# A change to a kernel

A Trainium2 kernel in raw Bass. Each change is traced through the code before it is run; then its result is given, and at the end why.

## The inputs

From the reference program:

~~~python
D_MODEL = 1024
BATCH = 1
SEQ = 2048
DEPTH = 1
DEC_BATCH = 1
DEC_SEQ = 64
PAST_LEN = 512
CHUNK = 64
N_HEADS = 8
HEAD_DIM = 64
ATTN_DIM = N_HEADS * HEAD_DIM
CONV_DIM = D_MODEL - ATTN_DIM
CONV_GROUPS = 8
CONV_W = 3
D_FF = 4 * D_MODEL
Q_BLOCK = 128
EPS = 1e-6
NEG_INF = -1e30
PROJ_DIM = 3 * ATTN_DIM + N_HEADS + 3 * CONV_DIM
kernel_name = "hymba_fox_shortconv_streaming_step"
_drawn_inputs = setup_inputs
def setup_inputs(seed: int = 0) -> dict:
    key = jax.random.key(seed)
    ks = jax.random.split(key, 24)
    f32 = jnp.float32
    nrm = lambda k, s, sc: jax.random.normal(k, s, f32) * sc
    gain = lambda k, s: 1.0 + 0.05 * jax.random.normal(k, s, f32)
    return {
        "x_prompt": nrm(ks[0], (BATCH, SEQ, D_MODEL), 1.0),
        "x_sample": nrm(ks[1], (DEC_BATCH, DEC_SEQ, D_MODEL), 1.0),
        "cache_k": nrm(ks[2], (DEPTH, DEC_BATCH, PAST_LEN, N_HEADS, HEAD_DIM), 1.0),
        "cache_v": nrm(ks[3], (DEPTH, DEC_BATCH, PAST_LEN, N_HEADS, HEAD_DIM), 1.0),
        "cache_logf": jax.nn.log_sigmoid(jax.random.uniform(ks[4], (DEPTH, DEC_BATCH, PAST_LEN, N_HEADS), f32, 1.0, 5.0)
                                          + jax.random.normal(ks[5], (DEPTH, DEC_BATCH, PAST_LEN, N_HEADS), f32)),
        "state_conv": nrm(ks[6], (DEPTH, DEC_BATCH, CONV_W - 1, CONV_DIM), 1.0),
        "g_pre_mix": gain(ks[7], (DEPTH, D_MODEL)),
        "w_in": nrm(ks[8], (DEPTH, D_MODEL, PROJ_DIM), D_MODEL ** -0.5),
        "b_f": jax.random.uniform(ks[9], (DEPTH, N_HEADS), f32, 1.0, 5.0),
        "conv_w": nrm(ks[10], (DEPTH, CONV_W, CONV_DIM), CONV_W ** -0.5),
        "g_attn_out": gain(ks[11], (DEPTH, ATTN_DIM)),
        "g_conv_out": gain(ks[12], (DEPTH, CONV_DIM)),
        "w_o": nrm(ks[13], (DEPTH, D_MODEL, D_MODEL), D_MODEL ** -0.5),
        "g_post_mix": gain(ks[14], (DEPTH, D_MODEL)),
        "g_pre_mlp": gain(ks[15], (DEPTH, D_MODEL)),
        "w_up": nrm(ks[16], (DEPTH, D_MODEL, D_FF), D_MODEL ** -0.5),
        "w_down": nrm(ks[17], (DEPTH, D_FF, D_MODEL), D_FF ** -0.5),
        "g_post_mlp": gain(ks[18], (DEPTH, D_MODEL)),
    }
def setup_inputs(seed=0):
    import zlib
    import numpy as np
    out = dict(_drawn_inputs(seed))
    spreads = {}
    factors = {}
    for name, (base, spread) in spreads.items():
        noise = np.random.default_rng([zlib.crc32(name.encode()), seed]).standard_normal(out[name].shape)
        drawn = base * np.exp(spread * noise) if base else spread * noise
        out[name] = __import__('jax').numpy.asarray(drawn.astype(out[name].dtype))
    for name, factor in factors.items():
        out[name] = (out[name] * factor).astype(out[name].dtype)
    return out
~~~

## The kernel

This version passes the check below. Parts that the changes do not touch are left out, as marked.

~~~python
import concourse.bass as bass
from concourse import mybir
from contextlib import ExitStack
import math
F32 = mybir.dt.float32
F32R = mybir.dt.float32r
ALU = mybir.AluOpType
ACT = mybir.ActivationFunctionType
AX = mybir.AxisListType
P = 128
D = 1024
SEQ = 2048
# ... lines 13 to 15 left out
HEADS = 8
HD = 64
# ... lines 18 to 24 left out
KB = D // P
# ... lines 26 to 29 left out
CJ = CD // P
# ... lines 31 to 39 left out
FIRST = [g[0] * P for g in GROUPS]
WIDE = [(ROWS if g == 2 else FIRST[g + 1]) - FIRST[g] for g in range(3)]
CW = [w // 2 for w in WIDE]
# ... lines 43 to 46 left out
W_SLOTS = 5
class Prefetch:
    def __init__(self, nc, ctx, sem):
        def region(name, size):
            base = nc.sbuf_base
            ctx.enter_context(nc.sbuf_tensor(name, [P, size // 4], F32))
# ... lines 53 to 56 left out
        at = self.rows_at
# ... lines 58 to 71 left out
        self.gains = ctx.enter_context(nc.sbuf_tensor("mix_gains", [P, KB], F32))
def load_queries_keys(sp, dr, head, q_hi, q_lo, k_hl, loaded):
    lines = bass.ds(head * HD, HD)
    for half in range(2):
# ... lines 76 to 87 left out
def project_inputs(nc, io, dr, sem, ident, pre):
    ctx = ExitStack()
    with ctx:
        def sb(name, shape, dt=F32):
            return ctx.enter_context(nc.sbuf_tensor(name, shape, dt))
# ... lines 93 to 97 left out
        w_raw = nc.alloc_sbuf_tensor_at("w_raw", [P, 2, KB, P], F32, offset=pre.tail_at)
        w_hi = sb("w_hi", [P, W_SLOTS, KB, P], F32R)
        w_lo = sb("w_lo", [P, W_SLOTS, KB, P], F32R)
# ... lines 101 to 126 left out
        before = sb("before", [P, LB, HEADS])
# ... lines 128 to 134 left out
        bank = [ctx.enter_context(nc.psum_tensor(f"proj{i}", [P, 512], F32)) for i in range(4)]
        h_bank = [ctx.enter_context(nc.psum_tensor(f"turn{i}", [P, 512], F32)) for i in range(2)]
        side = [ctx.enter_context(nc.psum_tensor(f"side{i}", [P, 512], F32)) for i in range(2)]
# ... lines 138 to 146 left out
        w_loaded = [sem(f"w_loaded{i}") for i in range(2)]
        w_hi_done, w_lo_done = sem("w_hi_done"), sem("w_lo_done")
# ... lines 149 to 167 left out
        blank = sem("blank")
# ... lines 169 to 257 left out
        def _(sp):
# ... lines 259 to 267 left out
            def store_q(g, j, n):
                done = 2 * (CJ * g + j) + n + 1
                rows, cols = slice(j * P, (j + 1) * P), slice(FIRST[g] + n * CW[g], FIRST[g] + (n + 1) * CW[g])
# ... lines 271 to 274 left out
            def store_k(g, j, n):
                done = 2 * (CJ * g + j) + n + 1
                rows, cols = slice(j * P, (j + 1) * P), slice(FIRST[g] + n * CW[g], FIRST[g] + (n + 1) * CW[g])
# ... lines 278 to 299 left out
            def store_conv(g, j):
                sp.wait_ge(conv_done, 2 * (CJ * g + j + 1))
                rows = slice(j * P, (j + 1) * P)
# ... lines 303 to 351 left out
            weights, rows = 5, 8
# ... lines 353 to 608 left out
        def _(dve):
# ... lines 610 to 615 left out
            def normalise(t):
                n = rows_of(t)
                place = x_in[0:n, t % 4, :]
# ... lines 619 to 726 left out
            def cumulate():
# ... lines 728 to 734 left out
                dve.scalar_tensor_tensor(ncum[:, :], side[SIDE_SUM % 2][:, 0:LB * HEADS], -1.0, before[:, :, :].rearrange("p a h -> p (a h)"),
                                         ALU.mult, ALU.subtract).then_inc(ncum_done, 1)
# ... lines 737 to 743 left out
            dve.tensor_tensor(wf[:, :, HEADS:], wf_raw[:, :, :], wf[:, :, 0:HEADS].bitcast(F32), ALU.subtract).then_inc(wf_done, 1)
# ... lines 745 to 807 left out
        def _(pe):
# ... lines 809 to 819 left out
            def multiply(g, p, n):
                u, i = unit(g, p, n), weight_of(g, p)
                out = take_bank(u)
                pe.wait_ge(w_lo_done, i + 1)
# ... lines 824 to 836 left out
            def value(g, i):
                u, t = unit(g, V_AT, i), GROUPS[g][i]
                out, n = take_bank(u), rows_of(t)
                pe.wait_ge(w_lo_done, WEIGHTS * g + 3 * CJ)
# ... lines 841 to 908 left out
            pe.transpose(side[0][:, 0:24], par_rows[:, :], ident[0:24, 0:24]).then_inc(side_done, 1)
            forget_rows(0)
            for g in range(3):
                for p in range(PLACES):
# ... lines 913 to 916 left out
                    if p == V_AT:
                        for i in range(len(GROUPS[g])):
                            value(g, i)
                            if i == 0 and t is not None:
# ... lines 921 to 923 left out
                    elif not (g == 0 and p < 2):
                        for n in range(2):
# ... lines 926 to 928 left out
                            if n == 0 and t is not None:
# ... lines 930 to 940 left out
            pe.transpose(out[0:4 * CJ, 0:P], tails[:, :, :].rearrange("p a j -> p (a j)"), ident[:, :]).then_inc(side_done, 1)
S_BANKS, T_BANKS, O_BANKS = 3, 3, 2
P_BUFS = 4
# ... lines 944 to 950 stand in the diff
        self.k, self.head, self.g, self.par = k, head, g, head % 2
        self.extra = g == EXTRA
        self.tiles = [QT] if self.extra else list(range(4 * g, 4 * g + 4))
        self.n = len(self.tiles)
        self.rows = slice(SEQ, ROWS) if self.extra else slice(4 * g * P, 4 * g * P + 4 * P)
        self.wide = P if self.extra else 512
        self.set = 0 if self.extra else g % 2
        self.before = None
# ... lines 959 to 961 left out
    def __init__(self, kind, group, at, tile=None, n=None, col=None, width=None, blocks=None, cols=None, turn=None, first=False, last=False):
        self.kind, self.group, self.at, self.par, self.g = kind, group, at, group.par, group.g
# ... lines 964 to 967 left out
def attention_steps():
# ... lines 969 to 972 left out
    for head in range(HEADS):
        for g in GROUP_ORDER:
            q = Group(len(groups), head, g)
            same = [p for p in groups if p.set == q.set and not (q.extra and p.head == head)]
# ... lines 977 to 983 left out
                    q.scores.append(step("S", q, tile=tile, n=n, col=col, width=width, last=n == len(pieces) - 1))
# ... lines 985 to 1001 left out
def attention_order(groups):
# ... lines 1003 to 1007 left out
    def end(engine, x):
# ... lines 1009 to 1041 left out
    while True:
        chosen = None
        for engine, kinds in FIRST_CHOICE.items():
# ... lines 1045 to 1051 left out
        if chosen is None:
            return queues
        start, engine, _, x = chosen
# ... lines 1055 to 1063 left out
def attend(nc, dr, sem, ident, pre, spent, front, block):
    ctx = ExitStack()
    with ctx:
        def sb(name, shape, dt=F32):
            return ctx.enter_context(nc.sbuf_tensor(name, shape, dt))
# ... lines 1069 to 1074 left out
        assert nc.sbuf_base == front.early_at + AXIS_BYTES
        nck = [pre.nck, sb("nck1", [P, LKEYS])]
        assert nc.sbuf_base >= front.early_end and nc.sbuf_base == front.rows_at
        sets = [sb("scores_a", [P, 4 * 1536]), sb("scores_b", [P, 4 * 2048])]
# ... lines 1079 to 1087 stand in the diff
        nmax = sb("nmax", [P, QM])
        total = sb("total", [P, QM])
        rtotal = sb("rtotal", [P, 2, 32])
        rtotal_t = sb("rtotal_t", [P, 2, 32])
        s_bank = [ctx.enter_context(nc.psum_tensor(f"s_bank{i}", [P, 512], F32)) for i in range(S_BANKS)]
        t_bank = [ctx.enter_context(nc.psum_tensor(f"t_bank{i}", [P, 512], F32)) for i in range(T_BANKS)]
        o_bank = [ctx.enter_context(nc.psum_tensor(f"o_bank{i}", [P, 512], F32)) for i in range(O_BANKS)]
        blank, recip_blank = sem("att_blank"), sem("recip_blank")
# ... lines 1096 to 1102 left out
        lo_done = sem("lo_done")
        used = sem("used")
        o_taken = sem("o_taken")
        added = sem("added")
# ... lines 1107 to 1112 stand in the diff
        final = {q.g: q for q in groups if q.head == HEADS - 1}
        last_turns = final[3].turns
        ALL_TAKEN = groups[-1].scores[-1].at + 1
        ALL_TURNED = groups[-1].turns[-1].at + 1
# ... lines 1117 to 1120 left out
            g, i = tile // 4, tile % 4
            pitch = 512 * (g + 1)
            return sets[g % 2][:, i * pitch:i * pitch + (tile + 1) * P]
        def loaded(head, first, fetched, each):
# ... lines 1125 to 1130 stand in the diff
        def wide(q):
            return q.rows.stop - q.rows.start
        @block.sync
        def _(sp):
            def store_scales(q):
                line = dr["rtotal"][q.head:q.head + 1, q.rows]
                pieces = line.rearrange("o (c b r) -> (o b) c r", c=q.n, r=32)
                sp.wait_ge(recip_done, q.k + 1)
                for b in range(wide(q) // (32 * q.n)):
                    sp.dma_start(pieces[b], rtotal_t[32 * b:32 * b + q.n, q.k % 2, :]).then_inc(rtotal_stored, 16)
            def load_scales(q):
                sp.wait_ge(rtotal_stored, 16 * q.stores)
# ... lines 1143 to 1163 stand in the diff
            front.load_rows(sp)
            store(groups[-1])
            for q in groups[-A_BUFS:]:
                stored(q)
        @block.gpsimd
        def _(pool):
            pool.memset(q_hi[1][:, ROWS:].bitcast(F32), 0.0)
            pool.memset(q_lo[1][:, ROWS:].bitcast(F32), 0.0).then_inc(blank, 1)
            pool.memset(v_hl[1][:, QT, :].bitcast(F32), 0.0).then_inc(blank, 1)
            for s in spent:
                pool.sem_clear(s)
            def fetch(head):
                par = head % 2
                pool.wait_ge(blank, 2)
# ... lines 1178 to 1197 stand in the diff
                    pool.wait_ge(taken, S_BANKS + ALL_TAKEN)
                    front.set_ones(pool)
# ... lines 1200 to 1208 stand in the diff
        def _(act):
# ... lines 1210 to 1216 stand in the diff
                    at = tile_at(x.tile) if x.tile < QT else tile_at(QT)[:, 0:PAST + DEC]
                    act.wait_ge(nmax_done, x.at + 1)
                    act.activation(at, at, ACT.Exp, bias=nmax[:, m:m + 1], accum_out=total[:, m:m + 1]).then_inc(exp_done, 1)
                elif x.kind == "T":
                    act.wait_ge(turned, 1 + x.at + 1)
                    act.wait_ge(used, x.at + 1)
                    act.activation(p_hi[:, x.at % P_BUFS, x.cols], t_bank[x.at % T_BANKS][:, x.cols], ACT.Copy).then_inc(hi_done, 1)
                else:
                    act.wait_ge(used, P_BUFS + q.products[-1].at + 1)
# ... lines 1226 to 1233 stand in the diff
        def _(dve):
            dve.sem_inc(taken, S_BANKS)
            dve.sem_inc(lo_done, T_BANKS)
            dve.memset(rtotal[:, :, :], 0.0).then_inc(recip_blank, 1)
            dve.wait_ge(recip_blank, 1)
            def step(x):
                q, par = x.group, x.par
                if x.kind == "S":
                    m = x.maximum.at % QM
                    if x is q.scores[0]:
                        if q.before:
                            dve.wait_ge(turned, 1 + q.before.turns[-1].at + 1)
                        if q.g == 0:
                            dve.wait_ge(*loaded(q.head, pre.nck_loaded, nck_fetched, 16))
# ... lines 1248 to 1251 left out
                    dve.tensor_tensor_reduce(out=tile_at(x.tile)[:, x.col:x.col + x.width], in0=s_bank[x.at % S_BANKS][:, 0:x.width],
                                             in1=nck[par][:, key:key + x.width], scale=1.0, scalar=4 * NEG, op0=ALU.add, op1=ALU.max,
# ... lines 1254 to 1258 left out
                else:
                    if x is last_turns[0]:
# ... lines 1261 to 1270 left out
                    dve.tensor_tensor(p_lo[:, x.at % P_BUFS, x.cols], t_bank[x.at % T_BANKS][:, x.cols], p_hi[:, x.at % P_BUFS, x.cols].bitcast(F32),
                                      ALU.subtract).then_inc(lo_done, 1)
# ... lines 1273 to 1275 left out
        def _(pe):
            pe.sem_inc(turned, 1)
            pe.sem_inc(used, P_BUFS)
            def step(x):
                q, par = x.group, x.par
                if x.kind == "S":
                    if q.g == 0 and x is q.scores[0]:
                        pe.wait_ge(*loaded(q.head, pre.qk_loaded, qk_fetched, 96))
# ... lines 1284 to 1293 left out
                elif x.kind == "T":
                    pe.wait_ge(exp_done, q.maxima[-1].at + 1)
                    pe.wait_ge(lo_done, x.at + 1)
                    bank = t_bank[x.at % T_BANKS]
# ... lines 1298 to 1305 left out
                else:
                    t, bank = x.turn, o_bank[q.k % O_BANKS]
                    pe.wait_ge(lo_done, T_BANKS + t.at + 1)
                    if x.first:
                        pe.wait_ge(*loaded(q.head, pre.v_loaded, v_fetched, 48))
                        pe.wait_ge(o_taken, q.k + 1)
                    for i, j in enumerate(x.blocks):
                        if q.extra:
                            out, at, vb = bank[:, 0:P], slice(i * P, (i + 1) * P), QT if j == CB else QT + 1 + j
                        else:
                            out, at, vb = bank[:, x.cols], x.cols, j
# ... lines 1317 to 1321 left out
        return {
            "scores_free": lambda pe: pe.wait_ge(taken, S_BANKS + ALL_TAKEN),
            "turns_free": lambda pe: pe.wait_ge(lo_done, T_BANKS + ALL_TURNED),
            "outputs_free": lambda pe: pe.wait_ge(o_taken, O_BANKS + len(groups)),
        }
AXIS_BYTES = 2 * RT * P * 4 + (ROWS + PAST) * 4
class MixFront:
    def __init__(self, nc, io, dr, sem, pre):
        self.io, self.dr, self.gains = io, dr, pre.gains
        self.end = pre.rows_at
# ... lines 1332 to 1338 stand in the diff
        self.rows_in_at = self.end
        self.a_in = self.tile("a_in", [P, 2, CJ, P])
        self.c_in = self.tile("c_in", [P, 2, CJ, P])
        self.squares = self.tile("mix_squares", [P, 2, CJ, P])
# ... lines 1343 to 1347 left out
        self.ones = self.tile("mix_ones", [P, 1])
        self.d_ac, self.r_ac = (self.tile(n, [P, 2, 2]) for n in ("d_ac", "r_ac"))
        self.early_end = self.end
        self.rows_at = self.end = self.early_at + AXIS_BYTES + LKEYS * 4
# ... lines 1352 to 1373 stand in the diff
                         allow_slow_non_contiguous=True).then_inc(self.S["gains_loaded"], 16)
    def load_first(self, sp):
        attn, conv = (self.dr[n].rearrange("(j p) r -> p j r", p=P) for n in ("attn_t", "conv_t"))
# ... lines 1377 to 1379 left out
        sp.dma_start(self.c_in[:, 1, :, :], conv[:, :, 0:P]).then_inc(self.c_loaded[1], 16)
    def load_rows(self, sp):
        sp.dma_start(self.g_post[:, :], self.io["g_post_mix"].to_broadcast([P, D])).then_inc(self.S["g_late_loaded"], 16)
# ... lines 1383 to 1397 stand in the diff
        dve.memset(self.c_in[:, 0, :, DEC:], 0.0).then_inc(self.S["blank"], 1)
        dve.memset(self.a_in[:, 0, :, DEC:], 0.0).then_inc(self.S["blank"], 1)
        dve.memset(self.x_in[DEC:, 0, :], 0.0).then_inc(self.S["blank"], 1)
# ... lines 1401 to 1404 left out
    def firsts(self, act, t, s):
        S = self.S
        if isinstance(t, int) and t == 0:
            act.wait_ge(S["blank"], 2)
# ... lines 1409 to 1411 left out
        act.activation(self.a_hi[:, s], self.a_in[:, s], ACT.Copy).then_inc(S["a_hi_done"], 1)
# ... lines 1413 to 1415 left out
        act.activation(self.c_hi[:, s], self.c_in[:, s], ACT.Copy).then_inc(S["c_hi_done"], 1)
    def sum_blocks(self, pool, t, s):
        S, q = self.S, self.squares
        if isinstance(t, int) and t == 0:
            pool.wait_ge(S["blank"], 2)
        for n, (rows, loaded) in enumerate(((self.a_in, self.a_loaded), (self.c_in, self.c_loaded))):
            pool.wait_ge(loaded[s], self.seen(t, s))
            if self.later(t, 1):
                pool.wait_ge(S["blocks_summed"], t)
            pool.tensor_tensor(q[:, n], rows[:, s], rows[:, s], ALU.mult).then_inc(S["squared"], 1)
        pool.wait_ge(S["squared"], 2 * t + 2)
        pool.tensor_tensor(q[:, :, 0:2, :], q[:, :, 0:2, :], q[:, :, 2:4, :], ALU.add).then_inc(S["halves_summed"], 1)
# ... lines 1428 to 1430 left out
        pool.tensor_tensor(self.square_sums[:, :, :], q[:, :, 0, :], q[:, :, 1, :], ALU.add).then_inc(S["blocks_summed"], 1)
    def rests(self, pool, t, s):
        S = self.S
        pool.wait_ge(S["a_hi_done"], t + 1)
        pool.tensor_tensor(self.a_lo[:, s], self.a_in[:, s], self.a_hi[:, s].bitcast(F32), ALU.subtract).then_inc(S["a_lo_done"], 1)
        pool.wait_ge(S["c_hi_done"], t + 1)
        pool.tensor_tensor(self.c_lo[:, s], self.c_in[:, s], self.c_hi[:, s].bitcast(F32), ALU.subtract).then_inc(S["c_lo_done"], 1)
def mix_rows(nc, io, dr, sem, ident, early, front, block, last_rows):
    ctx = ExitStack()
    with ctx:
        w_hi, w_lo, ones, a_in, c_in, square_sums = front.w_hi, front.w_lo, front.ones, front.a_in, front.c_in, front.square_sums
# ... lines 1442 to 1448 left out
        front.end = early.end
        junk = front.tile("junk", [P, D])
        scaled = front.tile("scaled", [P, D])
# ... lines 1452 to 1459 left out
        S, a_loaded, c_loaded, x_loaded = front.S, front.a_loaded, front.c_loaded, front.x_loaded
# ... lines 1461 to 1484 left out
        def _(sp):
            def load_ac(t, s):
# ... lines 1487 to 1490 left out
                sp.dma_start(a_in[:, s, :, 0:n], dr["attn_t"].rearrange("(j p) r -> p j r", p=P)[:, :, bass.ds(row, n)]).then_inc(a_loaded[s], 16)
# ... lines 1492 to 1511 left out
        def _(pool):
            def step(t, s):
# ... lines 1514 to 1516 left out
                if isinstance(t, int) and 11 <= t < 15:
                    for half in range(2):
                        pool.wait_ge(h2_stored[half], 96 - 32 * half)
# ... lines 1520 to 1523 left out
        def _(act):
# ... lines 1525 to 1540 left out
            def take_part(t, s):
# ... lines 1542 to 1545 left out
                act.activation(part[:, :], a_bank[:, :], ACT.Copy, scale=r_ac[:, s, 0:1]).then_inc(S["part_done"], 1)
            def back_out(t, s):
                if not isinstance(t, int) or t >= 2:
                    act.wait_ge(h2_stored[s], h2_seen(t - 2, s))
                for b in range(2):
                    act.wait_ge(S["h2_turned"], 2 * t + b + 1)
                    to = h2_hi[:, s, 4 * b:4 * b + 4]
                    act.activation(to if is_split(t) else to.bitcast(F32), h_bank[b][:, :].rearrange("p (k n) -> p k n", k=4), ACT.Copy).then_inc(S["h2_hi_done"], 1)
# ... lines 1554 to 1589 left out
        def _(dve):
            def front_variance(t, s):
                dve.wait_ge(S["rows_summed"], t + 1)
                dve.tensor_scalar(d_ac[:, s, :], q_bank[:, 0:2], 1.0 / CD, EPS, ALU.mult, ALU.add).then_inc(S["var_ac"], 1)
# ... lines 1594 to 1596 left out
            def mix(t, s):
                dve.wait_ge(S["c_mult"], t + 1)
                dve.wait_ge(S["part_done"], t + 1)
                dve.scalar_tensor_tensor(mixed[:, :], c_bank[:, :], r_ac[:, s, 1:2], part[:, :], ALU.mult, ALU.add).then_inc(S["mixed_done"], 1)
            def back_norm(t, s):
                dve.wait_ge(S["sq_m"], t + 1)
                dve.tensor_scalar(d_m[:, :], s_m[:, :], 1.0 / D, EPS, ALU.mult, ALU.add).then_inc(S["var_m"], 1)
# ... lines 1604 to 1606 left out
                dve.scalar_tensor_tensor(scaled[:, :], mixed[:, :], r_m[:, :], g_post[:, :], ALU.mult, ALU.mult).then_inc(S["scaled_done"], 1)
# ... lines 1608 to 1611 left out
                dve.tensor_tensor(x2[:, s, :], scaled[:, :], x_in[:, s, :], ALU.add).then_inc(S["x2_done"], 1)
            def back_second(t, s):
                dve.wait_ge(S["sq_2"], t + 1)
                dve.tensor_scalar(d_2[:, :], s_2[:, :], 1.0 / D, EPS, ALU.mult, ALU.add).then_inc(S["var_2"], 1)
# ... lines 1616 to 1620 left out
                dve.scalar_tensor_tensor(h2[:, :], x2[:, s, :], r_2[:, :], g_mlp[:, :], ALU.mult, ALU.mult).then_inc(S["h2_done"], 1)
            def h2_rest(t, s):
                for b in range(2):
                    dve.wait_ge(S["h2_hi_done"], 2 * t + b + 1)
                    dve.tensor_tensor(h2_lo[:, s, 4 * b:4 * b + 4], h_bank[b][:, :].rearrange("p (k n) -> p k n", k=4),
                                      h2_hi[:, s, 4 * b:4 * b + 4].bitcast(F32), ALU.subtract).then_inc(S["h2_lo_done"], 1)
            front_variance(0, 0)
            front_root(0, 0)
            dve.wait_ge(S["blank"], 3)
            dve.wait_ge(S["g_late_loaded"], 32)
# ... lines 1631 to 1646 left out
        def _(pe):
# ... lines 1648 to 1653 left out
            def multiply(bank, hi, lo, s, k0, done, halves=(0, 1)):
                for half in halves:
                    cols = slice(512 * half, 512 * half + 512)
                    for j in range(CJ):
                        for i, (a, w) in enumerate(((hi, w_hi), (hi, w_lo), (lo, w_hi))):
                            mm = pe.matmul(bank[:, cols], a[:, s, j, :], w[:, k0 + j, cols], start=(j == 0 and i == 0), stop=(j == CJ - 1 and i == 2))
# ... lines 1660 to 1673 stand in the diff
            def step(t, s):
                later = not isinstance(t, int) or t >= 1
                if is_tile(t) and later:
                    pe.wait_ge(S["part_done"], t)
# ... lines 1678 to 1704 left out
COUNT = [len(x) for x in ITEMS]
FIRST_ITEM = [sum(COUNT[:g]) for g in range(3)]
FIRST_TILE = [CHUNKS * f for f in FIRST_ITEM]
PRODUCTS = 7
ROWS_OF = [0, 5, 1, 4, 2, 6, 3]
BANK_OF = [0, 1, 2, 3, 0, 1, 2]
# ... lines 1711 to 1713 left out
H_BYTES = 2 * KH * 3 * P * 4
# ... lines 1715 to 1723 left out
class EarlyLoads:
    def __init__(self, nc, io, dr, sem):
        self.nc, self.io, self.dr = nc, io, dr
# ... lines 1727 to 1729 left out
        self.w_raw = nc.alloc_sbuf_tensor_at("m_raw_up", [P, KB, FC], F32, offset=self.base)
        self.h_at = self.end = self.base + self.w_bytes
        self.rows = []
# ... lines 1733 to 1736 left out
        self.w_loaded, self.h_loaded = sem("m_w_loaded"), [sem(f"m_first_rows{n}") for n in range(2)]
    def reuse(self, sem, front, keep):
        self.up = self.nc.alloc_sbuf_tensor_at("m_up_plain", [P, 2, 2, KB, FC], F32R, offset=front.early_at)
        self.head = self.nc.alloc_sbuf_tensor_at("m_up_head", [P, 2, KB, FC], F32R, offset=front.head_at)
        self.head_hi_done, self.w_hi_done, self.w_lo_done = sem("m_head_hi_done"), sem("m_w_hi_done"), sem("m_w_lo_done")
# ... lines 1742 to 1748 left out
    def banks(self):
        self.bank = [self.keep.enter_context(self.nc.psum_tensor(f"up_bank{i}", [P, 512], F32)) for i in range(2)]
        return self.bank
    def load_weights(self, sp):
        sp.dma_start(self.w_raw[:, :, :], self.io["w_up"].rearrange("o (k p) f -> (o p) k f", p=P)[:, :, 0:FC]).then_inc(self.w_loaded, 16)
    def load_rows(self, pool, n, part):
        h = self.rows[2 * n + part]
        rows = self.dr[("h2_hi", "h2_lo")[part]].rearrange("(k p) r -> p k r", p=P)
        if n == 0:
            pool.dma_start(h[:, :, 2 * P:], rows[:, :, SEQ:ROWS]).then_inc(self.h_loaded[0], 16)
        pool.dma_start(h[:, :, 0:2 * P], rows[:, :, 2 * n * P:2 * n * P + 2 * P]).then_inc(self.h_loaded[n], 16)
    def load_down(self, sp):
        sp.dma_start(self.dn_raw[:, :, :], self.io["w_down"].rearrange("o (f p) d -> (o p) f d", p=P)[:, 0:2, :]).then_inc(self.dn_loaded, 16)
    def load_second(self, sp):
        sp.wait_ge(self.head_lo_done, 2)
        sp.dma_start(self.w_raw[:, :, :], self.io["w_up"].rearrange("o (k p) f -> (o p) k f", p=P)[:, :, FC:2 * FC]).then_inc(self.w_loaded, 16)
    def split_down(self, act):
        act.wait_ge(self.dn_loaded, 16)
        act.activation(self.dn[0][:, :, :], self.dn_raw[:, :, :], ACT.Copy).then_inc(self.dn_hi_done, 1)
    def split_down_rest(self, dve):
        dve.wait_ge(self.dn_hi_done, 1)
        dve.tensor_tensor(self.dn[1][:, :, :], self.dn_raw[:, :, :], self.dn[0][:, :, :].bitcast(F32), ALU.subtract).then_inc(self.dn_lo_done, 1)
    def split_first(self, act):
        act.wait_ge(self.w_loaded, 16)
        for b in range(2):
            act.activation(self.head[:, 0, :, b * P:(b + 1) * P], self.w_raw[:, :, b * P:(b + 1) * P], ACT.Copy).then_inc(self.head_hi_done, 1)
    def split_rest(self, pool):
        for b in range(2):
            at = slice(b * P, (b + 1) * P)
            pool.wait_ge(self.head_hi_done, b + 1)
            pool.tensor_tensor(self.head[:, 1, :, at], self.w_raw[:, :, at], self.head[:, 0, :, at].bitcast(F32), ALU.subtract).then_inc(self.head_lo_done, 1)
# ... lines 1780 to 1787 left out
def mlp(nc, io, dr, sem, early, front):
    LAST = RT - 1
    ctx = ExitStack()
    with ctx:
# ... lines 1792 to 1797 left out
        def rows_tiles(j, at=None):
# ... lines 1799 to 1805 left out
        rows = [rows_tiles(0), rows_tiles(1)] + [rows_tiles(j, early.h_at + (j - 2) * H_BYTES) for j in (2, 3, 4)]
# ... lines 1807 to 1809 left out
        Place.at = front.early_at
# ... lines 1811 to 1824 left out
        Place.at = early.end
# ... lines 1826 to 1837 left out
        up_bank = early.bank + [ctx.enter_context(nc.psum_tensor(f"up_bank{i}", [P, 512], F32)) for i in (2, 3)]
        dn_bank = [ctx.enter_context(nc.psum_tensor(f"dn_bank{i}", [P, D], F32)) for i in range(2)]
        w_loaded, h_loaded = early.w_loaded, [sem(f"m_h_loaded{j}") for j in range(PRODUCTS)]
# ... lines 1841 to 1844 left out
        w_hi_done, w_lo_done = early.w_hi_done, early.w_lo_done
# ... lines 1846 to 1860 left out
        scaled, out_done, last_out = sem("m_scaled"), sem("m_out_done"), sem("m_last_out")
# ... lines 1862 to 2049 left out
        def _(pool):
# ... lines 2051 to 2097 left out
            def out_rows(f):
                n = item_rows(f)
                place = y[0:n, slot_of(f), :]
# ... lines 2101 to 2305 left out
        def _(dve):
# ... lines 2307 to 2318 left out
            def combine(g, i, late=(), ahead=None):
# ... lines 2320 to 2323 left out
                bank = [up_bank[b][:, 0:w] for b in BANK_OF]
# ... lines 2325 to 2363 left out
            def add(g, i, k):
                f, place = FIRST_ITEM[g] + k, y[:, k, :]
                bank = dn_bank[k % 2]
# ... lines 2367 to 2369 left out
                if is_final(g, i):
                    dve.tensor_tensor(sum_of(f), bank[:, :], place, ALU.add).then_inc(y_added, 1)
                else:
                    dve.tensor_tensor(place, bank[:, :], place, ALU.add).then_inc(y_added, 1)
            def add_first(i, o, k):
                n = first_tiles_before(i, o) + k - SUBS[o % 2][0]
                bank, place = dn_bank[(COUNT[0] * (o // 2) + k) % 2], y[:, k, :]
                dve.wait_ge(dn_done, n + 1)
                if isinstance(i, int) and i == 0 and o < 2:
                    dve.tensor_copy(place, bank[:, :]).then_inc(y_added, 1)
                elif isinstance(i, int) and i == PAIRS - 1 and o == 3:
                    dve.tensor_tensor(sum_of(k), bank[:, :], place, ALU.add).then_inc(y_added, 1)
                else:
                    dve.tensor_tensor(place, bank[:, :], place, ALU.add).then_inc(y_added, 1)
            def first_square(i, o, b):
                n, w = steps_before(i, o), SUB_COLS[o % 2]
                dve.wait_ge(first_hi_done, 2 * n + b + 1)
                dve.tensor_tensor(u[:, b, 0:w], u[:, b, 0:w], u[:, b, 0:w], ALU.mult).then_inc(first_sq_done, 1)
            def row_sums(i, cc):
# ... lines 2389 to 2394 left out
                dve.tensor_tensor(s3, a11, a21, ALU.subtract).then_inc(row_sums_done, 1)
                dve.wait_ge(row_sums_done, 4 * h + 1)
                dve.tensor_tensor(a21, a22, a21, ALU.add).then_inc(row_sums_done, 1)
                dve.tensor_tensor(s2, a22, s3, ALU.subtract).then_inc(row_sums_done, 1)
                dve.wait_ge(row_sums_done, 4 * h + 3)
                dve.tensor_tensor(s4, a12, s2, ALU.subtract).then_inc(row_sums_done, 1)
            def fold_sample():
                dve.wait_ge(rest_moved, 16)
                dve.tensor_tensor(y[0:DEC, 0, :], y[0:DEC, 0, :], x_in[1][0:DEC, :], ALU.add).then_inc(folded, 1)
            def scale(f):
                n = item_rows(f)
                place = y[0:n, slot_of(f), :]
# ... lines 2407 to 2409 left out
                dve.scalar_tensor_tensor(place, sum_of(f), rstd[0:n, f:f + 1], g_post[0:n, :], ALU.mult, ALU.mult).then_inc(scaled, 1)
# ... lines 2411 to 2456 left out
            place = y[:, slot_of(LAST), :]
            dve.wait_ge(scaled, LAST + 1)
            dve.wait_ge(x_loaded[LAST % 2], x_seen(LAST))
            dve.tensor_tensor(place, place, x_in[LAST % 2], ALU.add).then_inc(last_out, 1)
        @block.tensor
        def _(pe):
            def hidden_rows(g, j, part, k):
                return rows[j][g][:, :, part, k, :]
            def up_plain(i, o):
                x, cc = o % 2, o // 2
                n, w = steps_before(i, o), SUB_COLS[o % 2]
                if x == 0:
                    pe.wait_ge(w_lo_done, 2 * i + cc)
# ... lines 2470 to 2480 left out
            def down_plain(i, o):
# ... lines 2482 to 2488 left out
                for m, k in enumerate(range(*SUBS[x])):
                    bank = dn_bank[(COUNT[0] * cc + k) % 2]
# ... lines 2491 to 2504 left out
            def up(g, i):
                n, w = chunk(g, i), GROUP_COLS[g]
                later = not isinstance(n, int) or n >= 1
                for j in range(PRODUCTS):
                    pe.wait_ge(w_lo_done, CHUNKS - 1 + PRODUCTS * n + RANK[j] + 1)
# ... lines 2510 to 2522 left out
            def down(g, i):
# ... lines 2524 to 2526 left out
                for k, t in enumerate(ITEMS[g]):
# ... lines 2528 to 2532 left out
                    if is_first(g, i) and k < 2:
                        pe.wait_ge(scaled, FIRST_ITEM[g] - 1 + k)
                    bank = dn_bank[k % 2]
# ... lines 2536 to 2558 left out
def hymba_fox_shortconv_streaming_step_kernel(nc, io):
    def scratch(name, shape):
        return nc.dram_tensor(f"scratch_{name}", shape, F32, kind="Internal").ap()
    ctx = ExitStack()
    with ctx:
        def sem(name):
            return ctx.enter_context(nc.semaphore(name))
        ident = ctx.enter_context(nc.sbuf_tensor("ident", [P, P], F32))
        dr = {
            "q_hi": scratch("q_hi", [AD, ROWS]),
            "q_lo": scratch("q_lo", [AD, ROWS]),
            "k_hi": scratch("k_hi", [AD, ROWS + PAST]),
            "k_lo": scratch("k_lo", [AD, ROWS + PAST]),
            "v_hl": scratch("v_hl", [ROWS + PAST, HEADS, 2 * HD]),
            "conv_t": scratch("conv_t", [CD, ROWS]),
# ... lines 2574 to 2579 stand in the diff
            "h2_pairs": scratch("h2_pairs", [6 * P, 7 * QUARTER]),
            "x2": scratch("x2", [ROWS, D]),
        }
        early = EarlyLoads(nc, io, dr, sem)
# ... lines 2584 to 2599 left out
_INS = ["x_prompt", "x_sample", "cache_k", "cache_v", "cache_logf", "state_conv", "g_pre_mix", "w_in", "b_f", "conv_w",
        "g_attn_out", "g_conv_out", "w_o", "g_post_mix", "g_pre_mlp", "w_up", "w_down", "g_post_mlp"]
_OUTS = [("y_prompt", (1, SEQ, D)), ("y_sample", (1, DEC, D)),
         ("k_prompt", (1, 1, SEQ, HEADS, HD)), ("v_prompt", (1, 1, SEQ, HEADS, HD)), ("logf_prompt", (1, 1, SEQ, HEADS)),
         ("conv_prompt", (1, 1, CONV_W - 1, CD)),
         ("k_sample", (1, 1, DEC, HEADS, HD)), ("v_sample", (1, 1, DEC, HEADS, HD)), ("logf_sample", (1, 1, DEC, HEADS)),
# ... lines 2606 to 2612 left out
    arrays, io = {}, {}
# ... lines 2614 to 2616 left out
        io[name] = nc.dram_tensor(f"in_{name}", a.shape, _mybir.dt.from_np(a.dtype), kind="ExternalInput").ap()
    for name, shape in _OUTS:
        io[name] = nc.dram_tensor(f"out_{name}", shape, _mybir.dt.float32, kind="ExternalOutput").ap()
# ... lines 2620 to 2622 left out
~~~

## The check

Each version is built for the chip and then run in the instruction-level simulator with its race detector on. The run must end, and the outputs must be finite and agree with the reference within bounds. A version can fail by a data race, a semaphore race, a deadlock, NaN or inf, wrong values, a read of memory that it has not written, or a refusal by the build. The simulator fills memory that was never written with NaN and refuses most reads of bytes that still belong to an earlier tile.

## Change 1, to the kernel above

~~~diff
--- before.py
+++ after.py
@@ -944,7 +944,7 @@
 A_BUFS = 2
 EXTRA = QT // 4
 GROUP_ORDER = (0, EXTRA, 1, 2, 3)
-SPLITS = {0: (5, 6), EXTRA: (4,), 1: (7, 0, 1), 2: (2, 3)}
+W_FIRST, W_EVERY = 5, 3
 FIRST_CHOICE = {"pe": "TSV", "dve": "TS", "act": "TMO"}
 class Group:
     def __init__(self, k, head, g):
@@ -1079,9 +1079,10 @@
         v_hl = [pre.v_hl, sb("v_hl1", [P, NV, 2 * HD], F32R)]
         p_hi = sb("p_hi", [P, P_BUFS, 512], F32R)
         p_lo = sb("p_lo", [P, P_BUFS, 512], F32R)
-        o_t = sb("o_t", [P, 2, 2, 512])
-        att = sb("att", [P, A_BUFS, 512])
-        scales = sb("att_scales", [P, 2, 512])
+        o_t = sb("o_t", [P, 2, 512])
+        att = sb("att", [P, 512])
+        scales = sb("att_scales", [P, 512])
+        w_piece, w_piece_hi = sb("wo_piece", [P, D], F32R), sb("wo_piece_hi", [P, D], F32R)
         ident_r, mask_r = pre.ident_r, pre.mask_r
         QM = 2 * RT
         maxes = sb("maxes", [P, QM, 4])
@@ -1107,6 +1108,7 @@
         recip_made, recip_done, rtotal_stored = sem("recip_made"), sem("recip_done"), sem("rtotal_stored")
         scales_loaded = [sem(f"scales_loaded{i}") for i in range(2)]
         att_done = sem("att_done")
+        w_loaded, w_scaled, w_split, w_stored = (sem(f"wo_piece_{n}") for n in ("loaded", "scaled", "split", "stored"))
         att_stored = [sem(f"att_stored{i}") for i in range(A_BUFS)]
         groups = attention_steps()
         queues = attention_order(groups)
@@ -1125,6 +1127,8 @@
             if head == 0:
                 return first[0], each
             return fetched[head % 2], each * ((head + 1) // 2)
+        def side(q):
+            return slice(HD * (q.k % 2), HD * (q.k % 2) + HD)
         def sums(q):
             m = q.maxima[0].at % QM
             return slice(m, m + q.n)
@@ -1143,21 +1147,34 @@
                 if q.k >= 2:
                     sp.wait_ge(att_done, q.k - 1)
                 line = dr["rtotal"][q.head:q.head + 1, q.rows]
-                sp.dma_start(scales[0:HD, q.k % 2, 0:wide(q)], line.to_broadcast([HD, wide(q)])).then_inc(scales_loaded[q.k % 2], 16)
+                sp.dma_start(scales[side(q), 0:wide(q)], line.to_broadcast([HD, wide(q)])).then_inc(scales_loaded[q.k % 2], 16)
             def store(q):
                 sp.wait_ge(att_done, q.k + 1)
-                sp.dma_start(dr["attn_t"][q.head * HD:(q.head + 1) * HD, q.rows], att[0:HD, q.k % A_BUFS, 0:wide(q)]).then_inc(att_stored[q.k % A_BUFS], 16)
+                sp.dma_start(dr["attn_t"][q.head * HD:(q.head + 1) * HD, q.rows], att[side(q), 0:wide(q)]).then_inc(att_stored[q.k % A_BUFS], 16)
             def stored(q):
                 sp.wait_ge(att_stored[q.k % A_BUFS], 16 * (q.k // A_BUFS + 1))
+            def load_piece(k):
+                sp.wait_ge(w_split, 2 * k)
+                sp.wait_ge(w_stored, 32 * k)
+                sp.dma_start(w_piece[:, :].bitcast(F32), front.piece("w_o", k)).then_inc(w_loaded, 16)
+            def store_piece(k):
+                sp.wait_ge(w_split, 2 * k + 2)
+                sp.dma_start(front.piece("w_o_hi", k), w_piece_hi[:, :].bitcast(F32)).then_inc(w_stored, 16)
+                sp.dma_start(front.piece("w_o_lo", k), w_piece[:, :].bitcast(F32)).then_inc(w_stored, 16)
             front.load_gains(sp)
             for q in groups:
-                store_scales(q)
-                load_scales(q)
                 if q is final[3]:
                     sp.wait_ge(taken, S_BANKS + ALL_TAKEN)
                     stored(final[0])
                     stored(final[EXTRA])
                     front.load_first(sp)
+                store_scales(q)
+                load_scales(q)
+                k, at = divmod(q.k - W_FIRST, W_EVERY)
+                if 0 <= k < KB and at == 0:
+                    load_piece(k)
+                if 0 <= k < KB and at == 2:
+                    store_piece(k)
                 if q.k:
                     store(groups[q.k - 1])
             sp.wait_ge(used, P_BUFS + final[2].products[-1].at + 1)
@@ -1178,20 +1195,31 @@
                 if head >= 2:
                     pool.wait_ge(used, P_BUFS + groups[GROUPS_OF * (head - 1) - 1].products[-1].at + 1)
                 if head == HEADS:
+                    pool.wait_ge(w_stored, 32 * KB)
                     front.load_weights(pool)
                     return
                 load_queries_keys(pool, dr, head, q_hi[par], q_lo[par], k_hl[par], qk_fetched[par])
                 load_decay(pool, dr, head, nck[par], nck_fetched[par])
                 load_values(pool, dr, head, v_hl[par], v_fetched[par])
             def close(q):
-                place, halves = att[0:HD, q.k % A_BUFS, 0:wide(q)], [o_t[0:HD, q.k % 2, i, 0:wide(q)] for i in range(2)]
+                place, halves = att[side(q), 0:wide(q)], [o_t[side(q), i, 0:wide(q)] for i in range(2)]
                 pool.wait_ge(o_taken, O_BANKS + q.k + 1)
                 if q.k >= A_BUFS:
                     pool.wait_ge(att_stored[q.k % A_BUFS], 16 * (q.k // A_BUFS))
                 pool.tensor_tensor(place, halves[0], halves[1], ALU.add).then_inc(added, 1)
                 pool.wait_ge(added, q.k + 1)
                 pool.wait_ge(scales_loaded[q.k % 2], 16 * (q.k // 2 + 1))
-                pool.tensor_tensor(place, place, scales[0:HD, q.k % 2, 0:wide(q)], ALU.mult).then_inc(att_done, 1)
+                pool.tensor_tensor(place, place, scales[side(q), 0:wide(q)], ALU.mult).then_inc(att_done, 1)
+            def split_piece(k):
+                piece = w_piece[:, :].bitcast(F32)
+                pool.wait_ge(front.S["gains_loaded"], 32)
+                pool.wait_ge(w_loaded, 16 * (k + 1))
+                pool.tensor_scalar(piece, piece, front.gains[:, k:k + 1], None, ALU.mult).then_inc(w_scaled, 1)
+                pool.wait_ge(w_scaled, k + 1)
+                pool.wait_ge(w_stored, 32 * k)
+                pool.tensor_copy(w_piece_hi[:, :], piece).then_inc(w_split, 1)
+                pool.wait_ge(w_split, 2 * k + 1)
+                pool.tensor_tensor(w_piece[:, :], piece, w_piece_hi[:, :].bitcast(F32), ALU.subtract).then_inc(w_split, 1)
             fetch(1)
             for q in groups:
                 if q is final[3]:
@@ -1200,9 +1228,9 @@
                     front.sum_blocks(pool, 0, 0)
                     front.rests(pool, 0, 0)
                 close(q)
-                if q.head == HEADS - 1 and q.g in SPLITS:
-                    for k in SPLITS[q.g]:
-                        front.split_weights(pool, k)
+                k, at = divmod(q.k - W_FIRST, W_EVERY)
+                if 0 <= k < KB and at == 1:
+                    split_piece(k)
                 if q.g == GROUP_ORDER[-1] and q.head + 2 <= HEADS:
                     fetch(q.head + 2)
         @block.scalar
@@ -1210,7 +1238,7 @@
             act.sem_inc(o_taken, O_BANKS)
             def step(x):
                 q = x.group
-                if x is last_turns[6]:
+                if x is last_turns[13]:
                     front.firsts(act, 0, 0)
                 if x.kind == "M":
                     m = x.at % QM
@@ -1226,8 +1254,8 @@
                     if q.k >= 2:
                         act.wait_ge(added, q.k - 1)
                     bank = o_bank[q.k % O_BANKS]
-                    act.activation(o_t[0:HD, q.k % 2, 0, 0:q.wide], bank[0:HD, 0:q.wide], ACT.Copy)
-                    act.activation(o_t[0:HD, q.k % 2, 1, 0:q.wide], bank[HD:P, 0:q.wide], ACT.Copy).then_inc(o_taken, 1)
+                    act.activation(o_t[side(q), 0, 0:q.wide], bank[0:HD, 0:q.wide], ACT.Copy)
+                    act.activation(o_t[side(q), 1, 0:q.wide], bank[HD:P, 0:q.wide], ACT.Copy).then_inc(o_taken, 1)
             for x in queues["act"]:
                 step(x)
         @block.vector
@@ -1332,7 +1360,6 @@
         self.nc = nc
         self.head_at = self.end
         self.w_hi = self.tile("wo_hi", [P, KB, D], F32R)
-        self.w_raw = nc.alloc_sbuf_tensor_at("wo_raw", [P, KB, D], F32, offset=self.end)
         self.w_lo_at = self.end
         self.w_lo = self.tile("wo_lo", [P, KB, D], F32R)
         self.end = self.early_at = nc.sbuf_base
@@ -1352,22 +1379,25 @@
         self.g_post = self.tile("g_post", [P, D])
         self.g_mlp = self.tile("g_mlp", [P, D])
         self.x_in = self.tile("mx_in", [P, 2, D])
-        names = """blank w_scaled w_hi_done w_lo_done gains_loaded g_late_loaded ones_done
+        names = """blank gains_loaded g_late_loaded ones_done
                    a_hi_done a_lo_done squared halves_summed blocks_summed c_hi_done c_lo_done rows_summed var_ac std_ac rstd_ac
                    a_mult c_mult part_done mixed_done sq_m var_m std_m rstd_m scaled_done x2_done sq_2 var_2 std_2 rstd_2
                    h2_done h2_turned h2_hi_done h2_lo_done""".split()
         self.S = {n: sem("mix_" + n) for n in names}
         self.a_loaded, self.c_loaded, self.x_loaded = ([sem(f"mix_{n}{i}") for i in range(2)] for n in ("a_loaded", "c_loaded", "x_loaded"))
-        self.w_loaded = [sem(f"mix_w_loaded{k}") for k in range(KB)]
-        self.n_split = 0
+        self.w_loaded = [sem(f"mix_w_loaded{half}") for half in range(2)]
     def tile(self, name, shape, dt=F32):
         t = self.nc.alloc_sbuf_tensor_at(name, shape, dt, offset=self.end)
         self.end += (math.prod(shape[1:]) * 4 + 31) // 32 * 32
         return t
-    def load_weights(self, sp):
-        view = self.io["w_o"].rearrange("o (k p) n -> (o p) k n", p=P)
-        for k in (4, 5, 6, 7, 0, 1, 2, 3):
-            sp.dma_start(self.w_raw[:, k, :], view[:, k, :]).then_inc(self.w_loaded[k], 16)
+    def piece(self, name, k):
+        whole = self.io["w_o"][0] if name == "w_o" else self.dr[name]
+        return whole[k * P:(k + 1) * P, :]
+    def load_weights(self, queue):
+        for half in (1, 0):
+            ks = slice(CJ * half, CJ * half + CJ)
+            for tile, name in ((self.w_hi, "w_o_hi"), (self.w_lo, "w_o_lo")):
+                queue.dma_start(tile[:, ks, :].bitcast(F32), self.dr[name].rearrange("(k p) n -> p k n", p=P)[:, ks, :]).then_inc(self.w_loaded[half], 16)
     def load_gains(self, sp):
         for n, name in enumerate(("g_attn_out", "g_conv_out")):
             sp.dma_start(self.gains[:, n * CJ:(n + 1) * CJ], self.io[name].rearrange("o (j p) -> (o p) j", p=P),
@@ -1383,15 +1413,6 @@
         sp.dma_start(self.x_in[0:DEC, 0, :], self.io["x_sample"][0]).then_inc(self.x_loaded[0], 16)
         sp.dma_start(self.g_mlp[:, :], self.io["g_pre_mlp"].to_broadcast([P, D])).then_inc(self.S["g_late_loaded"], 16)
         sp.dma_start(self.x_in[:, 1, :], self.io["x_prompt"][0, 0:P, :]).then_inc(self.x_loaded[1], 16)
-    def split_weights(self, pool, k):
-        pool.wait_ge(self.w_loaded[k], 16)
-        pool.wait_ge(self.S["gains_loaded"], 32)
-        pool.tensor_scalar(self.w_raw[:, k, :], self.w_raw[:, k, :], self.gains[:, k:k + 1], None, ALU.mult).then_inc(self.S["w_scaled"], 1)
-        self.n_split += 1
-        pool.wait_ge(self.S["w_scaled"], self.n_split)
-        pool.tensor_copy(self.w_hi[:, k, :], self.w_raw[:, k, :]).then_inc(self.S["w_hi_done"], 1)
-        pool.wait_ge(self.S["w_hi_done"], self.n_split)
-        pool.tensor_tensor(self.w_lo[:, k, :], self.w_raw[:, k, :], self.w_hi[:, k, :].bitcast(F32), ALU.subtract).then_inc(self.S["w_lo_done"], 1)
     def set_ones(self, pool):
         pool.memset(self.ones[:, :], 1.0).then_inc(self.S["ones_done"], 1)
     def blank_rows(self, dve):
@@ -1660,14 +1681,14 @@
                 if halves[-1] == 1:
                     mm.then_inc(done, 1)
             last_rows["scores_free"](pe)
-            pe.wait_ge(S["w_lo_done"], CJ)
+            pe.wait_ge(front.w_loaded[1], 32)
             pe.wait_ge(S["c_lo_done"], 1)
             multiply(c_bank, c_hi, c_lo, 0, CJ, S["c_mult"], (0,))
             last_rows["turns_free"](pe)
             pe.wait_ge(S["ones_done"], 1)
             sum_squares(0)
             multiply(c_bank, c_hi, c_lo, 0, CJ, S["c_mult"], (1,))
-            pe.wait_ge(S["w_lo_done"], KB)
+            pe.wait_ge(front.w_loaded[0], 32)
             pe.wait_ge(S["a_lo_done"], 1)
             multiply(a_bank, a_hi, a_lo, 0, 0, S["a_mult"])
             sum_squares(1)
@@ -2574,6 +2595,8 @@
             "ncum": scratch("ncum", [HEADS, LKEYS]),
             "attn_t": scratch("attn_t", [AD, ROWS]),
             "rtotal": scratch("rtotal", [HEADS, ROWS]),
+            "w_o_hi": scratch("w_o_hi", [D, D]),
+            "w_o_lo": scratch("w_o_lo", [D, D]),
             "h2_hi": scratch("h2_hi", [D, ROWS]),
             "h2_lo": scratch("h2_lo", [D, ROWS]),
             "h2_t": scratch("h2_t", [D, ROWS]),
~~~

### Trace

1. Hunks in order.
- `SPLITS` becomes `W_FIRST, W_EVERY = 5, 3`.
- `o_t`, `att` and `scales` lose their slot dimension; new F32R tiles `w_piece`, `w_piece_hi` [128, 1024].
- New semaphores `w_loaded, w_scaled, w_split, w_stored`.
- `side(q)`: partitions 0:64 for even `q.k`, 64:128 for odd.
- Sync: `load_scales`/`store` use `side`; new `load_piece`/`store_piece`; the `final[3]` block moves ahead of `store_scales`.
- Pool: `fetch(HEADS)` waits on `w_stored`; `close` uses `side`; new `split_piece`.
- Pool loop: `split_piece` replaces `split_weights`.
- Act: `front.firsts` moves from `last_turns[6]` to `last_turns[13]`; the `o_t` copies use `side`.
- `MixFront`: `w_raw` and three semaphores go; `w_loaded` has two entries; `load_weights` reads `w_o_hi`/`w_o_lo` from DRAM; `split_weights` is removed.
- `mix_rows` PE waits `w_loaded[1]`, `w_loaded[0]` at 32.
- New scratch `w_o_hi`, `w_o_lo` [1024, 1024].

2. Schedule of pieces. There are 5 groups a head and 40 in all. `divmod(q.k - 5, 3)` gives a negative k below q.k = 5, which is skipped. k=0 loads at group 5, splits at 6, stores at 7. k=3 uses 14, 15, 16. k=7 uses 26, 27, 28. At q.k = 29, k = 8 is excluded by `k < KB`. All eight pieces are produced.

3. Reuse of `w_piece`. Can load k overwrite bytes still being stored or split?
- `load_piece(k)` waits `w_split >= 2k` and `w_stored >= 32k`. For k=1 that is 2 and 32, for k=7 it is 14 and 224.
- At that point the sync queue has issued exactly 2k stores, since `store_piece(k)` comes two groups later, so 32k is the full count. The Trainium skill, "DMA: Bandwidth & Descriptors", warns that a shared semaphore is safe only at the full count. No wait on 16 or 48 exists.
- Only one load is in flight on `w_loaded`, because load k+1 needs split k finished, so `16 * (k + 1)` has a single meaning.

4. Inside `split_piece`.
- `tensor_scalar` waits `w_loaded` and `gains_loaded` at 32 (two DMAs in `load_gains`).
- The copy waits `w_scaled >= k + 1` and, for the old `w_piece_hi`, `w_stored >= 32 * k`.
- The subtract waits `w_split >= 2k + 1`; the stores wait `2k + 2`.
- Every same-engine read after write has its wait.
- `gains[:, k]` holds rows k·128..k·128+127 of the gains (attn for k < 4, conv above), matching `piece("w_o", k)`; the removed code indexed `view[:, k, :]` the same way.

5. Cycle between sync and pool?
- Sync at group 5: `load_scales(5)` needs `att_done >= 4`, `load_piece(0)` needs nothing, `store(4)` needs `att_done >= 5`.
- Pool runs `close(6)` then `split_piece(0)`, whose load was issued at 5.
- Sync at 7 issues `load_scales(7)`, then waits `w_split >= 2`. Pool reaches `split_piece(0)` after `close(6)`, which needs `scales_loaded` from iteration 6 and `att_stored` of group 4 from iteration 5. Both were issued earlier.
- The last piece behaves alike at 26 to 28. `fetch(8)` comes after group 34 and waits `w_stored >= 256`, reached after iteration 28. No cycle forms.

6. `load_weights`.
- The DRAM read is ordered by `pool.wait_ge(w_stored, 32 * KB)`.
- Each half has two DMAs on its own semaphore and PE waits for the full 32. Half 1 is k 4..7, used by `multiply(..., CJ, ...)`; half 0 is k 0..3, used with `k0 = 0`. The a-multiply uses only `k0 + j` in 0..3.
- `w_hi` at `head_at` is now overwritten right after the `used` wait for group 34 (`groups[5 * 7 - 1]`), while head 7 still runs. The removed `split_weights` wrote `w_hi[5]`, `w_hi[6]` only after `close(35)` and the rest later.
- `MixFront` starts at `pre.rows_at`; which of head 6's even-parity buffers lie there is in lines left out. The printed `used` wait covers every PE product of head 6. The scores of group 34 precede its products, so reads of q, k, v and nck parity 0 are finished. This stays the open point.

7. Dtypes. `tile[:, ks, :].bitcast(F32)` makes source and destination both F32, so there is no cast. The bytes are the rounded values written by pool into F32R tiles. PE reads `w_hi`, `w_lo` as F32R with a DMA as producer. The Trainium skill does not say whether the build accepts that. The sync-queue DMAs are F32 to F32, legal for HWDGE, which cannot cast.

8. `side(q)` as the slot.
- With `A_BUFS = 2`, `q.k % 2` selects both the partition half and the semaphore.
- Act waits `added >= q.k - 1` before rewriting `o_t[side]`.
- Pool waits `att_stored[q.k % 2] >= 16 * (q.k // 2)`; for q.k = 2 that is 16, the store of group 0.
- `load_scales` waits `att_done >= q.k - 1`.
- All three pool operands start on the same partition, 0 or 64, so the equal-start rule for two SBUF inputs holds.
- Act for odd q copies `bank[0:64]` to partitions 64:128, a shift of 64 upward. The old code shifted `bank[HD:P]` down by 64. Both start at a quadrant boundary and span 64 partitions.
- `store` reads `att[side, 0:wide]`, the region `close` wrote.

9. Moved `final[3]` block. At q.k = 39 sync now waits `taken >= S_BANKS + ALL_TAKEN` before `store_scales(39)`.
- Do the last scores depend on anything sync issues later? `store(38)` and `load_scales(39)` feed only pool's `close(39)`. DVE's last scores need PE and `turned`.
- `stored(final[0])` (group 35) was issued at iteration 36 and `stored(final[EXTRA])` (group 36) at 37.
- `att_stored[1]` is waited at 16·18 with store 37 already issued at iteration 38. Can 37's increments fill the count? `close(37)` waited `att_stored[1] >= 16 * 18` before `att_done` rose, so the count was complete before store 37 was issued. The value may pass on to 304; the order of these stores and waits is unchanged by the diff. `att_stored[0]` at 16·19 now precedes store 38, as before.
- The old position followed `recip_done >= 40`. `a_in`/`c_in` sit at `early_at`, over parity-1 q/k, which are read only by scores, so `ALL_TAKEN` frees them. Some lines inside `load_first` are left out.

10. `firsts` at `last_turns[13]`. The index must exist: group 3 has 16 key blocks, so 16 turns if one per block; the construction is left out. A later `firsts` delays `a_hi_done`, and with it pool's `rests` and `close(39)`. Act's turns need PE and DVE only, and act's O step for 39 needs `added >= 38`, given before pool blocks. Act's O for group 38 could be queued after `firsts`, which needs only `load_first` and `blank`, neither of which depends on pool's `close(38)`. No cycle appears.

11. Space per partition. Old: 8192 + 4096 + 4096 = 16384 bytes. New: 4096 + 2048 + 2048 + 8192 = 16384. The total is equal. Semaphores: 4 + 2 added, 3 + 8 removed.

12. Weighing. No printed line shows a certain fault. The riskiest new access is the early DMA into `w_hi`, closed on the printed lines by `pool.wait_ge(used, P_BUFS + groups[...].products[-1].at + 1)` and `w_stored`. Next come a build refusal over F32R data written through an F32 view, and the upward partition shift on act. The forecast is a pass.

Verdict before the run: it passes the check (chance of passing: 66 in 100).

### Result

The version failed with a data race.

~~~text
RaceCondition: Serialization hazard (Pool instruction with Q7 core 4 reading SBUF partitions 64-79 then Pool instruction with Q7 core 0 reading SBUF partitions 64-79): the earlier instruction is Pool instruction #156 and engine Pool is only synchronized with Pool instructions through #155 when the current instruction issues; two Q7 cores both reading, or both writing, the same 16 SBUF partitions at the same time can corrupt data and hang the Pool engine (seen on trn2 hardware). Make the Pool engine wait for the earlier instruction's completion before it issues the current one.
Earlier instruction:
I-7292 :  PL TensorTensor wait:S[wo_piece_split]>=1 out=[dt.float32r@wo_piece_set:[[1024, 128], [1, 1024]]] in=[dt.float32@wo_piece_set:[[1024, 128], [1, 1024]], dt.float32@wo_piece_hi_set:[[1024, 128], [1, 1024]]] op=AluOpType.subtract  update:S[wo_piece_split]++1
Current instruction:
I-7295 :  PL TensorTensor wait:S[att_stored1]>=48 out=[dt.float32@att_set+32768:[[512, 64], [1, 512]]] in=[dt.float32@o_t_set+65536:[[1024, 64], [1, 512]], dt.float32@o_t_set+66048:[[1024, 64], [1, 512]]] op=AluOpType.add  update:S[added]++1
~~~

## Trying a fix

The earlier instruction, Pool #156, is the final subtract of `split_piece(0)`, with `w_split` at least 1; it spans partitions 0-127, so core 4 reads 64-79. The current one waits `att_stored1` at least 48, which is 16 * (7 // 2): the first add of `close(7)`. `side(q)` starts it at partition 64, so core 0 reads 64-79. Pool is synchronized only through #155. The change's `side(q)` in `close` sets this off. A repair that keeps `side(q)` needs a completion wait or an explicit drain wherever full-width and upper-half Pool work meet. The reverse meeting is `close(9)` before `split_piece(1)`, and every odd piece after it. `front.rests` before `close(39)` is another, and `close(39)` before the next phase's work likely another. Waits at these borders keep the half-partition layout.

~~~diff
--- before.py
+++ after.py
@@ -1228,10 +1228,14 @@
                     front.sum_blocks(pool, 0, 0)
                     front.rests(pool, 0, 0)
+                    pool.wait_ge(front.S["c_lo_done"], 1)
                 close(q)
                 k, at = divmod(q.k - W_FIRST, W_EVERY)
                 if 0 <= k < KB and at == 1:
+                    pool.wait_ge(att_done, q.k + 1)
                     split_piece(k)
+                    pool.wait_ge(w_split, 2 * k + 2)
                 if q.g == GROUP_ORDER[-1] and q.head + 2 <= HEADS:
                     fetch(q.head + 2)
+            pool.wait_ge(att_done, len(groups))
         @block.scalar
         def _(act):
~~~

Each added wait names an increment of a Pool instruction already issued: `q.k + 1` closes, `2 * k + 2` split steps, one `c_lo_done`, and 40 closes at the end. None can form a cycle, and later increments follow the waits in Pool order. No memory or semaphore is added. What remains is a fault hidden by this one: the early DMA into `w_hi` over buffers in left-out lines, or `last_turns[13]`. A pass is more likely than not. Chance of passing: 80 in 100.

The patched version passed the check.

The run confirms that the waits order the reported pair, and with all of them in place the check finds no other fault; the patched version was not run on a chip. It cures the fault and keeps `side(q)`. No run tested a hunk alone: the waits around `split_piece` are also taken at pieces whose neighbouring `close` starts at partition 0, more order than needed. The last wait guards left-out lines, a guess.

## Why change 1 failed

The deciding rule comes from the message: two Q7 cores must not both read, or both write, the same 16 partitions at once. In a Pool compute instruction the cores are counted from the operand's start partition, so tiles that differ do not help. The Trainium skill, "GPSIMD Engine Reference", agrees that consecutive Pool instructions are no barrier. The message reports corruption and hangs on trn2.

Before the change `close` used `0:HD`. It started at partition 0, as `split_weights` did, so each partition kept one core.

The trace in hindsight. No step asked whether Pool's compute instructions on the two sides of a `split_piece` boundary are ordered. Step 4 said "Every same-engine read after write has its wait", looking only inside the function. Step 8 said "All three pool operands start on the same partition, 0 or 64", which compares operands within one instruction and leaves open how two instructions meet. The equal-start rule that it cites is a rule for the operands of one instruction, so it could not clear these two Pool instructions against each other.

Step 5 even had the order `close(6)`, `split_piece(0)`. Reading one line further round the printed loop gives the next `close`, on the upper half, with no wait on the last `w_split`. Step 12's "No printed line shows a certain fault" is therefore false.

Step 9 is also wrong that `store(38)` feeds `close(39)`: that close waits on `att_stored[1]`, which `store(37)` raises, while `store(38)` raises `att_stored[0]`. The last scores wait on neither, so this slip has no part in the failure.

The counts of steps 2, 3, 5, 9 and 11 hold. The risks named in step 12 were not the cause: the early load into `w_hi`, the F32 view and the upward shift on act all stand in the patched version, which passes the check.

To carry over. When a change gives a Pool compute instruction another start partition, or puts it beside one with another start, list the Pool compute instructions before and after it that reach the same 16 partitions through a different core. Between the two look for a Pool wait that covers the earlier one's completion, even where the tiles differ and both only read or both only write.
